# A change to a kernel

A Trainium2 kernel in raw Bass. Each change is traced through the code before it is run; then its result is given, and at the end why.

## The inputs

From the reference program:

~~~python
D_MODEL = 1024
BATCH = 1
SEQ = 256
DEPTH = 2
DEC_BATCH = 8
DEC_SEQ = 1
PAST_LEN = 1024
PAGE_SIZE = 128
N_A_LAYERS = DEPTH // 2
N_B_LAYERS = DEPTH - N_A_LAYERS
CHUNK = 128
D_SGU = 2 * D_MODEL
SGU_GROUPS = 8
SGU_GROUP_DIM = D_SGU // SGU_GROUPS
N_HEADS = 16
QK_NOPE_DIM = 128
QK_ROPE_DIM = 64
V_HEAD_DIM = 128
Q_LORA_RANK = 384
KV_LORA_RANK = 256
ROPE_THETA = 10000.0
D_FF = -(-8 * D_MODEL // (3 * 256)) * 256
ATTN_SCALE = (QK_NOPE_DIM + QK_ROPE_DIM) ** -0.5
EPS = 1e-6
Q_BLOCK = 128
kernel_name = "yoco_chunk_sgu_mla_decoder_step"
_drawn_inputs = setup_inputs
def setup_inputs(seed: int = 0) -> dict:
    key = jax.random.key(seed)
    ks = jax.random.split(key, 26)
    f32 = jnp.float32
    def w(k, shape, fan_in):
        return jax.random.normal(k, shape, f32) * fan_in ** -0.5
    def gain(k, shape):
        return 1.0 + 0.05 * jax.random.normal(k, shape, f32)
    n_pages = PAST_LEN // PAGE_SIZE
    n_used = DEC_BATCH * n_pages
    n_phys = n_used + max(1, n_used // 4)
    perm = jax.random.permutation(ks[3], n_phys)[:n_used]
    page_table = perm.reshape(DEC_BATCH, n_pages).astype(jnp.int32)
    return {
        "x_prompt": jax.random.normal(ks[0], (BATCH, SEQ, D_MODEL), f32),
        "x_sample": jax.random.normal(ks[1], (DEC_BATCH, DEC_SEQ, D_MODEL), f32),
        "cache_kv_latent": jax.random.normal(ks[2], (n_phys, PAGE_SIZE, KV_LORA_RANK), f32),
        "cache_k_rope": jax.random.normal(ks[4], (n_phys, PAGE_SIZE, QK_ROPE_DIM), f32),
        "page_table": page_table,
        "norm_mix": gain(ks[5], (DEPTH, D_MODEL)),
        "sgu_w_in": w(ks[6], (N_A_LAYERS, D_MODEL, 2 * D_SGU), D_MODEL),
        "sgu_v_norm": gain(ks[7], (N_A_LAYERS, D_SGU)),
        "sgu_w_s": 0.5 * w(ks[8], (N_A_LAYERS, SGU_GROUPS, CHUNK, CHUNK), CHUNK),
        "sgu_b_s": 1.0 + 0.1 * jax.random.normal(ks[9], (N_A_LAYERS, SGU_GROUPS, CHUNK), f32),
        "sgu_w_out": w(ks[10], (N_A_LAYERS, D_SGU, D_MODEL), D_SGU),
        "norm_ffn": gain(ks[11], (DEPTH, D_MODEL)),
        "ffn_w_in": w(ks[12], (DEPTH, D_MODEL, 2 * D_FF), D_MODEL),
        "ffn_w_out": w(ks[13], (DEPTH, D_FF, D_MODEL), D_FF),
        "kv_norm": gain(ks[14], (D_MODEL,)),
        "w_dkv": w(ks[15], (D_MODEL, KV_LORA_RANK + QK_ROPE_DIM), D_MODEL),
        "kv_latent_norm": gain(ks[16], (KV_LORA_RANK,)),
        "w_uk": w(ks[17], (KV_LORA_RANK, N_HEADS, QK_NOPE_DIM), KV_LORA_RANK),
        "w_uv": w(ks[18], (KV_LORA_RANK, N_HEADS, V_HEAD_DIM), KV_LORA_RANK),
        "w_dq": w(ks[19], (N_B_LAYERS, D_MODEL, Q_LORA_RANK), D_MODEL),
        "q_norm": gain(ks[20], (N_B_LAYERS, Q_LORA_RANK)),
        "w_uq": w(ks[21], (N_B_LAYERS, Q_LORA_RANK, N_HEADS * (QK_NOPE_DIM + QK_ROPE_DIM)), Q_LORA_RANK),
        "w_o": w(ks[22], (N_B_LAYERS, N_HEADS * V_HEAD_DIM, D_MODEL), N_HEADS * V_HEAD_DIM),
        "final_norm": gain(ks[23], (D_MODEL,)),
    }
def setup_inputs(seed=0):
    import zlib
    import numpy as np
    out = dict(_drawn_inputs(seed))
    spreads = {}
    factors = {'q_norm': 8.0}
    for name, (base, spread) in spreads.items():
        noise = np.random.default_rng([zlib.crc32(name.encode()), seed]).standard_normal(out[name].shape)
        drawn = base * np.exp(spread * noise) if base else spread * noise
        out[name] = __import__('jax').numpy.asarray(drawn.astype(out[name].dtype))
    for name, factor in factors.items():
        out[name] = (out[name] * factor).astype(out[name].dtype)
    return out
~~~

## The kernel

This version passes the check below. Parts that the changes do not touch are left out, as marked.

~~~python
from contextlib import ExitStack
import numpy as np
import concourse.bass as bass
from concourse import mybir
F32 = mybir.dt.float32
F32R = mybir.dt.float32r
I32 = mybir.dt.int32
ACT = mybir.ActivationFunctionType
ALU = mybir.AluOpType
AX = mybir.AxisListType.X
P = 128
D = 1024
NP_, NS = 256, 8
T = NP_ + NS
# ... lines 15 to 17 left out
GROUPS = 8
FF = 2816
KF = FF // P
H = 16
PAIRS = H // 2
LAT, ROPE, NOPE = 256, 64, 128
KL = LAT // P
# ... lines 25 to 31 stand in the diff
PAST = 1024
THETA = 10000.0
BLK = 8
SLAB = BLK * P
RING = 4
AHEAD = 3
BANKS = 4
FO = 3
STAGES = {}
_s = _n = 0
for _name, _chunks, _slabs in (("v", KS, KS), ("u", KS, KS), ("so", KD, 2 * KD), ("fi0", 2 * KF, 2 * KF),
                               ("fo0", KD, FO * KD), ("dq", KQ, KQ), ("kv", 4, 4), ("hd", 8 * PAIRS, 2 * PAIRS),
# ... lines 44 to 48 left out
NORMS = [("mix0", D, KD), ("v", DS, KS), ("ffn0", D, KD), ("mix1", D, KD), ("q", QR, KQ), ("lat", LAT, KL),
# ... lines 50 to 53 left out
STEPS = 5
def wait(eng, sem, c, i=0, k=0):
    if isinstance(i, int):
        if c + k * i > 0:
# ... lines 58 to 64 stand in the diff
            return c.enter_context(nc.sbuf_tensor(name, shape, dt))
        def sem(name):
            return ctx.enter_context(nc.semaphore(name))
        ps = ctx.enter_context(nc.psum_tensor("ps", [P, 8, 512], F32))
# ... lines 69 to 74 left out
        ident = sb("ident", [P, P])
        ones = sb("ones", [P, P])
        Ra = sb("Ra", [P, T])
        Rb = sb("Rb", [P, T])
        Rc = sb("Rc", [P, T])
        ms = sb("ms", [P, T])
        yr = sb("yr", [P, T])
        yy = sb("yy", [P, T])
        acc = sb("acc", [P, T])
        sq = sb("sq", [P, 2, T])
        tt = sb("tt", [P, 3, T])
# ... lines 86 to 88 left out
        gl = sb("gl", [P, KL, 1])
        gq = sb("gq", [P, KQ, 1])
        tab = sb("tab", [1, NS * PAGES], I32)
        G = {"mix0": 0, "mix1": 1, "ffn0": 2, "ffn1": 3, "kv": 4, "final": 5}
# ... lines 93 to 99 stand in the diff
            wshi = sb("wshi", [P, GROUPS, P], F32R, a)
            wslo = sb("wslo", [P, GROUPS, P], F32R, a)
            bsb = sb("bsb", [P, GROUPS, P], c=a)
            ws00 = sb("ws00", [P, GROUPS, 1], c=a)
            vn = sb("vn", [P, 2, NP_], c=a)
            vs = sb("vs", [P, KS, NS], c=a)
# ... lines 106 to 112 left out
        with ExitStack() as f:
# ... lines 114 to 116 left out
        uvhi = sb("uvhi", [P, H * KL, P], F32R)
        uvlo = sb("uvlo", [P, H * KL, P], F32R)
        cT = sb("cT", [P, KL, T])
        kr = sb("kr", [P, T])
# ... lines 121 to 130 stand in the diff
        rih = sb("rih", [P, 2, 2])
        ohi = sb("ohi", [P, H, T], F32R)
        olo = sb("olo", [P, H, T], F32R)
# ... lines 134 to 140 stand in the diff
            with ExitStack() as b1:
                uvraw = sb("uvraw", [P, H * KL, P], c=b1)
            with ExitStack() as b2:
                qnhi = sb("qnhi", [P, 2, T], F32R, b2)
                qnlo = sb("qnlo", [P, 2, T], F32R, b2)
                qrhi = sb("qrhi", [P, T], F32R, b2)
# ... lines 147 to 174 stand in the diff
        psum_read = sem("psum_read")
        sq_done, acc_done, sum_done, root_done, norm_step, rms_ready = map(
            sem, ("sq_done", "acc_done", "sum_done", "root_done", "norm_step", "rms_ready"))
        xhi_done, xlo_done = map(sem, ("xhi_done", "xlo_done"))
        gelu_done, wshi_done, wslo_done, vn_done, vs_done, vt_done, vthi_done, vtlo_done = map(
            sem, ("gelu_done", "wshi_done", "wslo_done", "vn_done", "vs_done", "vt_done", "vthi_done", "vtlo_done"))
        mix_done, mixr_done, mbs_done, gt_done, ghi_done, glo_done = map(
            sem, ("mix_done", "mixr_done", "mbs_done", "gt_done", "ghi_done", "glo_done"))
        silu_done, act_done, ahi_done, alo_done = map(sem, ("silu_done", "act_done", "ahi_done", "alo_done"))
        cqhi_done, cqlo_done, rope_step, kr_done, krz_done, krhi_done, krlo_done = map(
            sem, ("cqhi_done", "cqlo_done", "rope_step", "kr_done", "krz_done", "krhi_done", "krlo_done"))
        c_done, cthi_done, ctlo_done, cn_done, cnhi_done, cnlo_done, cns_done, rcs_done, uvhi_done, uvlo_done = map(
            sem, ("c_done", "cthi_done", "ctlo_done", "cn_done", "cnhi_done", "cnlo_done", "cns_done", "rcs_done",
                  "uvhi_done", "uvlo_done"))
        q_done, qnhi_done, qnlo_done, qr_done, qrhi_done, qrlo_done, qlhi_done, qs_done = map(
            sem, ("q_done", "qnhi_done", "qnlo_done", "qr_done", "qrhi_done", "qrlo_done", "qlhi_done", "qs_done"))
        sc_done, sm_done, max_done, nm_done, exp_done, ri_done, pn_done, pt_done, pthi_done, ptlo_done = map(
            sem, ("sc_done", "sm_done", "max_done", "nm_done", "exp_done", "ri_done", "pn_done", "pt_done",
# ... lines 193 to 211 stand in the diff
            sp.dma_start(h[:], xT.rearrange("(k p) t -> p k t", p=P)).then_inc(h_in, 16)
            sp.dma_start(gn[:].rearrange("p g k o -> p (g k o)"), gains).then_inc(gains_in, 16)
            def load(c, i=0, k=0):
                wait(sp, lo_ready, c - RING + 1, i, k)
                sp.dma_start(raw[:, c % RING, :], w_stream[i * k + c if k else c]).then_inc(raw_ready[c % RING], 16)
            for c in range(RING):
                load(c)
            sp.dma_start(tab[:], table).then_inc(tab_in, 16)
            first = (STAGES["wo"][0] + AHEAD + RING) // RING
            with sp.Fori(1, first) as i:
                for c in range(RING):
                    load(c, i, RING)
            done = first * RING
            for c in range(done, STAGES["wo"][0] + AHEAD + RING):
# ... lines 226 to 243 stand in the diff
            with sp.Fori(0, (SLABS - done) // RING) as i:
                for c in range(RING):
                    load(done + c, i, RING)
            for c in range(done + (SLABS - done) // RING * RING, SLABS):
                load(c)
            for m in range(0, KD, 2):
                sp.wait_ge(y_done, m + 2)
                sp.dma_start(y_out[:, m:m + 2, :], h[:, m:m + 2, :]).then_inc(y_saved, 16)
            sp.wait_ge(y_saved, 16 * KD // 2)
        @block.gpsimd
        def _(pool):
            pool.dma_start(gv[:].rearrange("p k o -> p (k o)"), v_gain).then_inc(sgu_in, 16)
# ... lines 256 to 260 left out
            pool.dma_start(gl[:].rearrange("p k o -> p (k o)"), lat_gain).then_inc(rope_in, 16)
            pool.dma_start(gq[:].rearrange("p k o -> p (k o)"), q_gain).then_inc(rope_in, 16)
            pool.memset(ones[:], 1.0).then_inc(const_done, 1)
            pool.memset(eps[:], EPS).then_inc(const_done, 1)
            pool.memset(ident[:], 0.0).then_inc(const_done, 1)
            pool.memset(mask[:], 0.0).then_inc(const_done, 1)
            pool.memset(masks[:], 0.0).then_inc(const_done, 1)
            pool.wait_ge(const_done, 5)
            pool.affine_select(out=ident[:], in_=ident[:], compare_op=ALU.not_equal, fill=1.0, base=0,
                               pattern=[[-1, P]], channel_multiplier=1).then_inc(const_done, 1)
            for at in (0, 2 * P):
                pool.affine_select(out=mask[:, at:at + P], in_=mask[:, at:at + P], compare_op=ALU.is_ge, fill=NEG,
# ... lines 273 to 279 stand in the diff
                               pattern=[[0, GROUPS], [1, P]], channel_multiplier=-1).then_inc(wsm_done, 1)
            pool.wait_ge(vs_done, KS)
            pool.dma_start(v_out, vs[:]).then_inc(v_saved, 16)
            wait(pool, slab_used, STAGES["dq"][0])
            pool.dma_start(uvraw[:], w_uv).then_inc(uv_in, 16)
            pool.wait_ge(c_done, KL)
# ... lines 286 to 291 stand in the diff
        def _(act):
            def split(c, i=0, k=0):
                if isinstance(i, int) and c + k * i >= SLABS:
# ... lines 295 to 297 left out
                act.activation(whi[:, c % RING, :], raw[:, c % RING, :], ACT.Copy).then_inc(hi_ready, 1)
            def square(q, m, src, i=0, k=0):
                wait(act, acc_done, ACC0[q] + m - 1, i, k)
                act.activation(sq[:, m % 2, :], src, ACT.Square).then_inc(sq_done, 1)
            def root(name):
# ... lines 303 to 305 left out
                act.activation(yr[:], ps[:, 4, 0:T], ACT.Sqrt, bias=eps[:, 0:1],
                               scale=1.0 / NORMS[q][1]).then_inc(root_done, 1)
            def prepare(name, m, i=0, k=0):
                at = i * k + m if k else m
# ... lines 310 to 312 left out
                act.activation(xhi[:, at, :], h[:, at, :], ACT.Copy,
                               scale=gn[:, G[name], at, :]).then_inc(xhi_done, 1)
                if name == "mix1":
                    act.activation(x2hi[:, at, :], h[:, at, :], ACT.Copy,
                                   scale=gn[:, G["kv"], at, :]).then_inc(xhi_done, 1)
# ... lines 318 to 420 left out
            def pair(p, i=0, k=0, q=True, back=True):
                hd = lambda e: 2 * p + e
                n = HD_N + 8 * p
                if back:
                    for e in range(2):
                        wait(act, nm_done, hd(e) - 1, i, 2 * k)
                        for part, (lo, hi_) in enumerate(((0, P), (P, 3 * P))):
                            act.activation(pr[:, e, lo:hi_], pr[:, e, lo:hi_], ACT.Exp, bias=nmh[:, e, part:part + 1],
                                           accum_out=rsh[:, e, part:part + 1]).then_inc(exp_done, 1)
# ... lines 430 to 456 left out
                if back:
                    for e in range(2):
                        wait(act, uv_done, hd(e) - 1, i, 2 * k)
                        act.activation(ohi[:, i * (2 * k) + (hd(e) - 2) if k else hd(e) - 2, 0:NP_], ps[:, 6 + e, 0:NP_],
                                       ACT.Copy).then_inc(ohi_done, 1)
            act.wait_ge(cn_done, 2)
            act.activation(cNhi[:].rearrange("p a b -> p (a b)"), ps[:, 6, :], ACT.Copy).then_inc(cnhi_done, 1)
            act.wait_ge(uv_in, 16)
            act.activation(uvhi[:], uvraw[:], ACT.Copy).then_inc(uvhi_done, 1)
            pair(0, back=False)
            pair(1)
            with act.Fori(0, PAIRS // 2 - 1) as i:
# ... lines 469 to 494 stand in the diff
            residual("wo", "ffn1", 2, 4, KD)
            ffn_in(1)
            residual("fo1", "final", FO, 4, KD)
            root("final")
        @block.vector
        def _(dve):
            def lo_of(out, full, hi):
                return dve.tensor_tensor(out, full, hi.bitcast(F32), ALU.subtract)
            def split(c, i=0, k=0):
                if isinstance(i, int) and c + k * i >= SLABS:
# ... lines 505 to 528 left out
            def prepare(name, m, i=0, k=0):
                at = i * k + m if k else m
# ... lines 531 to 612 left out
            def residual(stage, name, per, unroll):
                s0, n0 = STAGES[stage]
                def chunk(m, i, k):
                    at = i * k + m if k else m
# ... lines 617 to 661 left out
            for d in range(KQ):
                dve.wait_ge(slab_used, s0 + d + 1)
                scaled(tt[:, d, :], n0 + d, Ra)
# ... lines 665 to 667 left out
                dve.scalar_tensor_tensor(out=cqlo[:, d, :], in0=tt[:, d, :], scalar=gq[:, d, :],
                                         in1=cqhi[:, d, :].bitcast(F32), op0=ALU.mult,
                                         op1=ALU.subtract).then_inc(cqlo_done, 1)
            s0, n0 = STAGES["kv"]
            for e in range(2):
# ... lines 673 to 679 stand in the diff
                    scaled(cT[:, e, :], n0 + e, Ra)
                    split(s0 + e + AHEAD)
                    if e == 0:
                        inverse_root("q", Rb)
                    add_square(NQ["lat"], e)
                else:
                    scaled(tt[:, e - KL, :], n0 + e, Ra)
                    split(s0 + e + AHEAD)
            dve.wait_ge(psum_read, n0 + 4)
            dve.tensor_tensor(tt[:, 0, :], tt[:, 0, :], cosb[:], ALU.mult).then_inc(rope_step, 1)
            dve.tensor_tensor(tt[:, 1, :], tt[:, 1, :], sinb[:], ALU.mult).then_inc(rope_step, 1)
# ... lines 691 to 712 left out
            def pair(p, i=0, k=0, q=True, back=True):
                hd = lambda e: 2 * p + e
# ... lines 715 to 733 left out
                if q:
                    split(HD_S + 2 * p + AHEAD, i, 2 * k)
                    for e in range(2):
                        wait(dve, q_done, 6 * p + e + 1, i, 6 * k)
                        scaled(tt[:, e, :], n + e, Rb)
                    for e in range(2):
                        wait(dve, qnhi_done, hd(e) + 1, i, 2 * k)
                        lo_of(qnlo[:, e, :], tt[:, e, :], qnhi[:, e, :]).then_inc(qnlo_done, 1)
                    wait(dve, q_done, 6 * p + 3, i, 6 * k)
                    scaled(tt[:, 2, :], n + 2, ms)
                    wait(dve, q_done, 6 * p + 4, i, 6 * k)
                    scaled(sq[:, 0, :], n + 3, yy)
                    wait(dve, psum_read, n + 4, i, 8 * k)
                    dve.tensor_tensor(sq[:, 1, :], tt[:, 2, :], sq[:, 0, :], ALU.add).then_inc(qr_done, 1)
# ... lines 748 to 754 stand in the diff
                        wait(dve, pthi_done, hd(e) - 1, i, 2 * k)
                        lo_of(ptlo[:, e, :], ps[:, 6 + e, 0:3 * P], pthi[:, e, :]).then_inc(ptlo_done, 1)
                if q:
                    for e in range(2):
                        for c in range(KL):
                            bank = (n + 4 + 2 * e + c) % BANKS
                            wait(dve, qlhi_done, 4 * p + 2 * e + c + 1, i, 4 * k)
                            dve.tensor_copy(qsl[:, c, :, i * (2 * k) + hd(e) if k else hd(e)],
                                            ps[:, bank, NP_:T]).then_inc(qs_done, 1)
                            lo_of(qllo[:, e, c, :], ps[:, bank, 0:T], qlhi[:, e, c, :]).then_inc(psum_read, 1)
                if back:
                    for e in range(2):
                        wait(dve, olhi_done, hd(e) - 1, i, 2 * k)
                        lo_of(ollo[:, e].rearrange("p c k -> p (c k)"), ps[:, 6 + e, :],
# ... lines 769 to 771 left out
                if back:
                    for e in range(2):
                        wait(dve, ohi_done, hd(e) - 1, i, 2 * k)
                        at = i * (2 * k) + (hd(e) - 2) if k else hd(e) - 2
                        lo_of(olo[:, at, 0:NP_], ps[:, 6 + e, 0:NP_], ohi[:, at, 0:NP_]).then_inc(olo_done, 1)
            pair(0, back=False)
            pair(1)
            with dve.Fori(0, PAIRS // 2 - 1) as i:
# ... lines 780 to 829 stand in the diff
            residual("wo", "ffn1", 2, 4)
            ffn_in(1)
            residual("fo1", "final", FO, 4)
            inverse_root("final", Ra)
            for m in range(KD):
                dve.scalar_tensor_tensor(out=h[:, m, :], in0=h[:, m, :], scalar=gn[:, G["final"], m, :], in1=Ra[:],
                                         op0=ALU.mult, op1=ALU.mult).then_inc(y_done, 1)
        @block.tensor
        def _(pe):
# ... lines 839 to 842 left out
            def main(c, n, blocks, rhs, i=0, ks=0, kn=0, ready=None):
                wait(pe, psum_read, n - BANKS + 1, i, kn)
                out = ps[:, n % BANKS, 0:T]
                for b in range(blocks):
# ... lines 847 to 852 left out
                    last = passes(out, whi[:, s % RING, w], wlo[:, s % RING, w], *rhs(b), b == 0, b == blocks - 1)
# ... lines 854 to 871 left out
            def mix(u_, i):
                slot = u_ % 2
# ... lines 874 to 876 left out
                for a in range(2):
                    last = passes(ps[:, 7, a * P:a * P + P], vthi[:, slot, a, :], vtlo[:, slot, a, :],
                                  wshi[:, g, :], wslo[:, g, :], True, True)
                last.then_inc(mix_done, 1)
            def u_chunk(u_, i):
                first = isinstance(i, int) and u_ == 0
# ... lines 883 to 956 left out
            def scores(p, i=0, k=0):
                wait(pe, qrlo_done, p + 1, i, k)
                for e in range(2):
                    wait(pe, psum_read, HD_N + 8 * p + 6 + 2 * e, i, 8 * k)
                    wait(pe, sm_done, 2 * p + e - 1, i, 2 * k)
                    for lo, width, q0 in ((0, P, 0), (P, 2 * P, P)):
# ... lines 963 to 967 left out
                        last = passes(out, qrhi[:, qs], qrlo[:, qs], krzhi[:, e, 0:width], krzlo[:, e, 0:width],
                                      False, True)
                    last.then_inc(sc_done, 1)
            def turn(p, i=0, k=0):
                for e in range(2):
                    hd = 2 * p - 2 + e
                    wait(pe, pn_done, 2 * hd + 2, i, 4 * k)
                    wait(pe, olo_done, hd - 1, i, 2 * k)
                    for b in range(3):
                        last = pe.transpose(ps[:, 6 + e, b * P:b * P + P], pr[:, e, b * P:b * P + P], ident[:])
                    last.then_inc(pt_done, 1)
            def attend(p, i=0, k=0):
                for e in range(2):
                    wait(pe, ptlo_done, 2 * p - 1 + e, i, 2 * k)
                    for c in range(KL):
# ... lines 983 to 985 left out
                        last = passes(ps[:, 6 + e, c * NP_ + P:(c + 1) * NP_], cNhi[:, 1, w], cNlo[:, 1, w],
# ... lines 987 to 989 left out
            for kb in range(2):
                for c in range(KL):
                    last = pe.transpose(ps[:, 6, kb * LAT + c * P:kb * LAT + c * P + P], cT[:, c, kb * P:kb * P + P], ident[:])
            last.then_inc(cn_done, 1)
            for c in range(KL):
                last = pe.transpose(ps[0:NS, 7, c * P:c * P + P], cT[:, c, NP_:T], ident[:])
            last.then_inc(cn_done, 1)
            pe.wait_ge(cqlo_done, KQ)
            def out_of_latent(p, i=0, k=0):
                for e in range(2):
                    hd = 2 * p - 2 + e
                    wait(pe, ollo_done, hd + 1, i, 2 * k)
                    for c in range(KL):
                        last = passes(ps[:, 6 + e, 0:NP_], uvhi[:, 2 * hd + c, :], uvlo[:, 2 * hd + c, :],
# ... lines 1004 to 1013 left out
            for p in range(1, PAIRS):
# ... lines 1015 to 1018 left out
                scores(p)
                out_of_latent(p)
            turn(PAIRS)
# ... lines 1022 to 1085 stand in the diff
                    last = passes(ps[:, 0, hd * NS:hd * NS + NS], uvhi[:, 2 * hd + c, :], uvlo[:, 2 * hd + c, :],
                                  olshi[:, c, hd, :], olslo[:, c, hd, :], c == 0, c == KL - 1)
            last.then_inc(uvs_done, 1)
            pe.wait_ge(olos_done, 1)
# ... lines 1090 to 1092 left out
def _slabs(w, per_chunk):
    K, M = w.shape
    w = w.reshape(K // P, P, M // P, P).transpose(2, 0, 1, 3)
# ... lines 1096 to 1099 left out
def _rope_columns(w):
    half = ROPE // 2
    return w, np.concatenate([w[..., half:], w[..., :half]], axis=-1)
def kernel(**inputs):
# ... lines 1104 to 1111 left out
        both = np.stack([_slabs(w[:, :FF], 1), _slabs(w[:, FF:], 1)], axis=1)
# ... lines 1113 to 1128 left out
    w_stream = np.concatenate(parts, axis=0)
    assert w_stream.shape[0] == SLABS
    rows = lambda g: np.ascontiguousarray(g.reshape(-1, P).T)
    gains = np.stack([x["norm_mix"][0], x["norm_mix"][1], x["norm_ffn"][0], x["norm_ffn"][1], x["kv_norm"],
# ... lines 1133 to 1136 left out
    cos, sin = np.cos(angle).astype(f32), np.sin(angle).astype(f32)
    arrays = {
        "xT": np.concatenate([x["x_prompt"].reshape(NP_, D), x["x_sample"].reshape(NS, D)]).T,
        "w_stream": w_stream,
        "w_uv": x["w_uv"].reshape(KL, P, H, P).transpose(1, 2, 0, 3).reshape(P, H * KL, P),
        "gains": gains.reshape(6, KD, P).transpose(2, 0, 1).reshape(P, 6 * KD),
        "v_gain": rows(x["sgu_v_norm"][0]),
        "lat_gain": rows(x["kv_latent_norm"]),
        "q_gain": rows(x["q_norm"][0]),
        "wsT": x["sgu_w_s"][0].transpose(2, 0, 1),
        "ws00_in": np.broadcast_to(x["sgu_w_s"][0][:, 0, 0], (P, GROUPS)),
# ... lines 1148 to 1154 stand in the diff
    outs = {"y_out": (P, KD, T), "c_out": (P, KL, T), "kr_out": (ROPE, T), "v_out": (P, KS, NS)}
    nc = bacc.Bacc("TRN2", target_bir_lowering=False, num_devices=1)
    args = [nc.dram_tensor(k, a.shape, mybir.dt.from_np(a.dtype), kind="ExternalInput").ap() for k, a in arrays.items()]
    args += [nc.dram_tensor(k, shape, F32, kind="ExternalOutput").ap() for k, shape in outs.items()]
    build(nc, *args)
    r = run(nc, [arrays], core_ids=[0]).results[0]
    def tokens(a):
        return np.ascontiguousarray(a.transpose(2, 1, 0).reshape(a.shape[2], -1))
    y, c, v = tokens(r["y_out"]), tokens(r["c_out"]), tokens(r["v_out"])
    krot = np.ascontiguousarray(r["kr_out"].T)
    return (y[:NP_][None], y[NP_:][:, None], c[:NP_][None], krot[:NP_][None], c[NP_:][:, None], krot[NP_:][:, None],
            v[None, :, None])
~~~

## The check

Each version is built for the chip and then run in the instruction-level simulator with its race detector on. The run must end, and the outputs must be finite and agree with the reference within bounds. A version can fail by a data race, a semaphore race, a deadlock, NaN or inf, wrong values, a read of memory that it has not written, or a refusal by the build. The simulator fills memory that was never written with NaN and refuses most reads of bytes that still belong to an earlier tile. The race detector takes semaphore waits and drains, with what follows from them, as order. Queue order serves between TensorE's matmuls and transposes, except in the row-tile case below; on another engine it does not order a compute instruction's write after an earlier compute instruction's read, whatever the distance. It also counts as data races, when nothing orders them, two engines on one PSUM bank and 32-partition quadrant, reads included; two matmuls from different row tiles of one tiling mode into one bank and quadrant; and two Pool instructions in which different Q7 cores both read or both write the same 16 partitions, the cores being counted from each operand's start partition. A wait on an engine's compute instruction covers its earlier compute instructions. Most reads of SBUF or PSUM bytes last written under another tensor's name are refused, padding included.

## Change 1, to the kernel above

~~~diff
--- before.py
+++ after.py
@@ -25,7 +25,8 @@
 QR = 384
 KQ = QR // P
 PAGES, PHYS = 8, 80
-ROW = LAT + ROPE
+KEYT = LAT + ROPE
+HALF = PAGES // 2
 SCALE = float((NOPE + ROPE) ** -0.5)
 EPS = 1e-6
 NEG = -3.0e38
@@ -58,7 +59,7 @@
             eng.wait_ge(sem, c + k * i)
     else:
         eng.wait_ge(sem, i * k + c if k else c)
-def build(nc, xT, w_stream, w_uv, gains, v_gain, lat_gain, q_gain, wsT, ws00_in, bs, cosT, sinT, cache, table,
+def build(nc, xT, w_stream, w_uv, gains, v_gain, lat_gain, q_gain, wsT, ws00_in, bs, cosT, sinT, keysT, rows, table,
           y_out, c_out, kr_out, v_out):
     with ExitStack() as ctx:
         def sb(name, shape, dt=F32, c=ctx):
@@ -93,7 +94,7 @@
         cosb = sb("cosb", [P, T])
         sinb = sb("sinb", [P, T])
         mask = sb("mask", [P, 3 * P])
-        masks = sb("masks", [NS, NS, H])
+        masks = sb("masks", [H, NS, NS])
         with ExitStack() as a:
             v = sb("v", [P, KS, T], c=a)
             wsraw = sb("wsraw", [P, GROUPS, P], c=a)
@@ -121,10 +122,12 @@
         cThi = sb("cThi", [P, KL, NP_], F32R)
         cTlo = sb("cTlo", [P, KL, NP_], F32R)
         cNs = sb("cNs", [NS, LAT])
-        cNhi = sb("cNhi", [P, 2, LAT], F32R)
-        cNlo = sb("cNlo", [P, 2, LAT], F32R)
-        krzhi = sb("krzhi", [P, 2, NP_], F32R)
-        krzlo = sb("krzlo", [P, 2, NP_], F32R)
+        with ExitStack() as n:
+            cNhi = sb("cNhi", [P, 2, LAT], F32R, n)
+            cNlo = sb("cNlo", [P, 2, LAT], F32R, n)
+            krzhi = sb("krzhi", [P, 2, NP_], F32R, n)
+            krzlo = sb("krzlo", [P, 2, NP_], F32R, n)
+        rows0 = sb("rows0", [P, PAGES, LAT])
         mxh = sb("mxh", [P, 2, 2])
         nmh = sb("nmh", [P, 2, 2])
         rsh = sb("rsh", [P, 2, 2])
@@ -134,7 +137,7 @@
         x2hi = ohi[:, 0:KD, :]
         x2lo = olo[:, 0:KD, :]
         qsl = sb("qsl", [P, KL, NS, H])
-        qsr = sb("qsr", [P, NS, H])
+        qsr = sb("qsr", [P, 2, NS, H])
         with ExitStack() as b:
             cqhi = sb("cqhi", [P, KQ, T], F32R, b)
             cqlo = sb("cqlo", [P, KQ, T], F32R, b)
@@ -147,28 +150,38 @@
                 qrlo = sb("qrlo", [P, T], F32R, b2)
                 qlhi = sb("qlhi", [P, 2, KL, T], F32R, b2)
                 qllo = sb("qllo", [P, 2, KL, T], F32R, b2)
+                b2_end = sb("b2_end", [P, 1], c=b2)
                 pr = sb("pr", [P, 2, 3 * P], c=b2)
         pthi = xhi[:, 4:7, :].rearrange("p a b -> p (a b)")[:, 0:6 * P].rearrange("p (e k) -> p e k", e=2)
         ptlo = xlo[:, 4:7, :].rearrange("p a b -> p (a b)")[:, 0:6 * P].rearrange("p (e k) -> p e k", e=2)
         olhi = xhi[:, 0:4, :].rearrange("p a b -> p (a b)")[:, 0:8 * P].rearrange("p (e c k) -> p e c k", e=2, c=KL)
         ollo = xlo[:, 0:4, :].rearrange("p a b -> p (a b)")[:, 0:8 * P].rearrange("p (e c k) -> p e c k", e=2, c=KL)
-        NPG = PAGES + 1
-        page = sb("page", [P, 2, PAGES, ROW])
-        pgL = sb("pgL", [P, PAGES, KL, P])
-        pgR = sb("pgR", [ROPE, PAGES, P])
-        ss = sb("ss", [P, NPG, H])
-        pp = sb("pp", [P, NPG, H])
-        pm = sb("pm", [P, H])
-        psm = sb("psm", [P, H])
-        mxc = sb("mxc", [H, 1])
-        dg = sb("dg", [H, H])
-        ri = sb("ri", [P, H])
-        ols = tt[:, 0:1, 0:KL * H * NS].rearrange("p a (c h s) -> p (a c) h s", c=KL, h=H)
+        kt = sb("kt", [P, 2, PAGES, KEYT])
+        pr_end = sb("pr_end", [P, 2 * 3 * P + P // 2])
+        rows1 = sb("rows1", [P, PAGES, LAT])
+        row_of = (rows0, rows1)
+        qf = sb("qf", [P, 2, 4, H])
+        nm = sb("nm", [H, 2, 1])
+        rs = sb("rs", [H, 2, 3])
+        rt = sb("rt", [H, 2, 1])
+        ri = sb("ri", [H, 2, 1])
+        mxs = sb("mxs", [H, 2, 1])
+        mxn = sb("mxn", [H, NS, 1])
+        nsc = sb("nsc", [H, NS, NS])
+        probs = (sq[0:H].rearrange("p a t -> p (a t)")[:, 0:HALF * P],
+                 tt[0:H].rearrange("p a t -> p (a t)")[:, 0:HALF * P])
+        probs_new = tt[0:H].rearrange("p a t -> p (a t)")[:, HALF * P:HALF * P + NS]
+        pT = yr[:, 0:PAGES * H].rearrange("p (g h) -> p g h", g=PAGES)
+        pT_new = yr[0:NS, PAGES * H:(PAGES + 1) * H]
+        os_ = (ms[0:H, 0:LAT], yy[0:H, 0:LAT])
+        ns_row = tt[0:NS, 2, 0:NS * H]
+        ols = Rc[:, 0:NS * KL * H].rearrange("p (s x) -> p s x", s=NS)
         olshi = xhi[:, 7:8, 0:KL * H * NS].rearrange("p a (c h s) -> p (a c) h s", c=KL, h=H)
         olslo = xlo[:, 7:8, 0:KL * H * NS].rearrange("p a (c h s) -> p (a c) h s", c=KL, h=H)
         raw_ready = [sem(f"raw_ready{r}") for r in range(RING)]
         h_in, gains_in, sgu_in, rope_in, uv_in, tab_in = map(sem, ("h_in", "gains_in", "sgu_in", "rope_in", "uv_in", "tab_in"))
-        page_ready = [sem(f"page_ready{r}") for r in range(2)]
+        keys_ready = [sem(f"keys_ready{r}") for r in range(2)]
+        rows_ready = [sem(f"rows_ready{r}") for r in range(2)]
         v_saved, ckr_saved, y_saved = map(sem, ("v_saved", "ckr_saved", "y_saved"))
         const_done, wsm_done = map(sem, ("const_done", "wsm_done"))
         hi_ready, lo_ready, slab_used = map(sem, ("hi_ready", "lo_ready", "slab_used"))
@@ -193,19 +206,19 @@
                   "pthi_done", "ptlo_done"))
         pv_done, olhi_done, ollo_done, uv_done, ohi_done, olo_done = map(
             sem, ("pv_done", "olhi_done", "ollo_done", "uv_done", "ohi_done", "olo_done"))
-        tr_done, ev_act, ev_dve, ssc_done, ssr_done, pm_done, mxt_done, mxc_done, dg_done, mxb_done = map(
-            sem, ("tr_done", "ev_act", "ev_dve", "ssc_done", "ssr_done", "pm_done", "mxt_done", "mxc_done",
-                  "dg_done", "mxb_done"))
-        sub_done, sexp_done, psm_done, ssum_done, sri_done, spv_done, ols_done, olshi_done, olslo_done = map(
-            sem, ("sub_done", "sexp_done", "psm_done", "ssum_done", "sri_done", "spv_done", "ols_done", "olshi_done",
-                  "olslo_done"))
+        snT_done, snr_done, snt_done, nsc_done, mxn_done, qsr_done, qf_done = map(
+            sem, ("snT_done", "snr_done", "snt_done", "nsc_done", "mxn_done", "qsr_done", "qf_done"))
+        ssc_done, mxs_done, snm_done, sexp_done, srt_done, sri_done, spt_done, ptc_done, spv_done, os_done = map(
+            sem, ("ssc_done", "mxs_done", "snm_done", "sexp_done", "srt_done", "sri_done", "spt_done", "ptc_done",
+                  "spv_done", "os_done"))
+        olt_done, ols_done, olshi_done, olslo_done = map(sem, ("olt_done", "ols_done", "olshi_done", "olslo_done"))
         uvs_done, ohis_done, olos_done, y_done = map(sem, ("uvs_done", "ohis_done", "olos_done", "y_done"))
         X0 = {"mix0": 0, "ffn0": KD, "mix1": 2 * KD, "ffn1": 4 * KD}
         HD_S, HD_N = STAGES["hd"]
-        def turned(b):
-            if b < 4:
-                return (pgL[:, 2 * b:2 * b + 2].rearrange("p a c k -> p (a c k)"), ps[:, b, :])
-            return (pgR[:, 4 * (b - 4):4 * (b - 4) + 4].rearrange("p a k -> p (a k)"), ps[0:ROPE, b, :])
+        def pages_of(e, t, i, out, source, ready):
+            for g in range(PAGES):
+                at = e.value_load(tab[0:1, bass.ds(i * (2 * PAGES) + (t * PAGES + g), 1)], min_val=0, max_val=PHYS - 1)
+                e.dma_start(out[:, g, :], source[at]).then_inc(ready, 16)
         block = ctx.enter_context(nc.Block())
         @block.sync
         def _(sp):
@@ -226,18 +239,15 @@
                 load(c)
             done = STAGES["wo"][0] + AHEAD + RING
             sp.wait_ge(tab_in, 16)
-            wait(sp, olo_done, H)
-            def load_pages(t, i):
-                wait(sp, spv_done, t - 1, i, 2)
-                for g in range(PAGES):
-                    at = sp.value_load(tab[0:1, bass.ds(i * (2 * PAGES) + (t * PAGES + g), 1)],
-                                       min_val=0, max_val=PHYS - 1)
-                    sp.dma_start(page[:, t, g, :], cache[at]).then_inc(page_ready[t], 16)
+            sp.wait_ge(sc_done, H)
+            def load_keys(t, i):
+                wait(sp, ssc_done, t - 1, i, 2)
+                pages_of(sp, t, i, kt[:, t], keysT, keys_ready[t])
             for t in range(2):
-                load_pages(t, 0)
+                load_keys(t, 0)
             with sp.Fori(1, NS // 2) as i:
                 for t in range(2):
-                    load_pages(t, i)
+                    load_keys(t, i)
             while done % RING:
                 load(done)
                 done += 1
@@ -273,7 +283,7 @@
                                    base=0, pattern=[[-1, P]], channel_multiplier=1).then_inc(const_done, 1)
             for sign in (1, -1):
                 pool.affine_select(out=masks[:], in_=masks[:], compare_op=ALU.is_ge, fill=NEG, base=0,
-                                   pattern=[[-sign, NS], [0, H]], channel_multiplier=sign).then_inc(const_done, 1)
+                                   pattern=[[-sign, NS], [sign, NS]], channel_multiplier=0).then_inc(const_done, 1)
                 pool.wait_ge(const_done, 9 if sign == 1 else 10)
             pool.wait_ge(sgu_in, 64)
             pool.affine_select(out=wsraw[:], in_=wsraw[:], compare_op=ALU.is_ge, fill=0.0, base=0,
@@ -286,6 +296,16 @@
             pool.dma_start(c_out, cT[:]).then_inc(ckr_saved, 16)
             pool.wait_ge(kr_done, 1)
             pool.dma_start(kr_out, kr[0:ROPE, :]).then_inc(ckr_saved, 16)
+            pool.wait_ge(tab_in, 16)
+            def load_rows(t, i):
+                wait(pool, spv_done, t - 1, i, 2)
+                pages_of(pool, t, i, row_of[t], rows, rows_ready[t])
+            pool.wait_ge(pv_done, H)
+            for t in range(2):
+                load_rows(t, 0)
+            with pool.Fori(1, NS // 2) as i:
+                for t in range(2):
+                    load_rows(t, i)
             pool.wait_ge(v_saved, 16)
             pool.wait_ge(ckr_saved, 32)
         @block.scalar
@@ -469,26 +489,29 @@
                 for p in (2, 3):
                     pair(p, i, 2)
             pair(PAIRS, q=False)
-            def sample(t, i, new=True, back=True):
-                if new:
-                    for b in (0, 2, 4):
-                        wait(act, tr_done, 6 * t + b + 1, i, 12)
-                        evacuate(act, b).then_inc(ev_act, 1)
-                if back:
-                    wait(act, sub_done, t, i, 2)
-                    wait(act, spv_done, t - 1, i, 2)
-                    act.activation(pp[:], ss[:], ACT.Exp).then_inc(sexp_done, 1)
-            def evacuate(e, b):
-                out, src = turned(b)
-                return e.activation(out, src, ACT.Copy)
+            def exponentials(t, i):
+                wait(act, snm_done, t + 1, i, 2)
+                wait(act, spt_done, t, i, 2)
+                for half in range(2):
+                    act.activation(probs[half], ps[0:H, 2 * t + half, :], ACT.Exp, bias=nm[:, t, :], scale=SCALE,
+                                   accum_out=rs[:, t, half:half + 1]).then_inc(sexp_done, 1)
+                act.activation(probs_new, nsc[:, i * 2 + t, :], ACT.Exp, bias=nm[:, t, :], scale=SCALE,
+                               accum_out=rs[:, t, 2:3]).then_inc(sexp_done, 1)
+            def take_out(t, i):
+                o = t % 2
+                wait(act, olt_done, t + 1, i, 2)
+                act.activation(ols[:, i * 2 + t, :], ps[:, 7, o * KL * H:(o + 1) * KL * H],
+                               ACT.Copy).then_inc(ols_done, 1)
             for t in range(2):
-                sample(t, 0, back=t > 0)
+                exponentials(t, 0)
             with act.Fori(1, NS // 2) as i:
                 for t in range(2):
-                    sample(t, i)
-            sample(NS, 0, new=False)
+                    exponentials(t, i)
+                    take_out(t - 2, i)
+            take_out(NS - 2, 0)
+            take_out(NS - 1, 0)
             act.wait_ge(ols_done, NS)
-            act.activation(olshi, ols, ACT.Copy).then_inc(olshi_done, 1)
+            act.activation(olshi, ols.rearrange("p s (c h) -> p c h s", c=KL), ACT.Copy).then_inc(olshi_done, 1)
             act.wait_ge(uvs_done, 1)
             act.activation(ohi[:, :, NP_:T], ps[:, 0, 0:H * NS].rearrange("p (a b) -> p a b", a=H),
                            ACT.Copy).then_inc(ohis_done, 1)
@@ -673,7 +696,7 @@
                 other = slice(64 * (1 - e), 64 * (1 - e) + 64)
                 dve.memset(krzhi[other, e, :].bitcast(F32), 0.0).then_inc(krz_done, 1)
                 dve.memset(krzlo[other, e, :].bitcast(F32), 0.0).then_inc(krz_done, 1)
-            dve.memset(qsr[ROPE:P], 0.0).then_inc(qs_done, 1)
+            dve.memset(qsr[ROPE:P, 0], 0.0).then_inc(qs_done, 1)
             for e in range(4):
                 dve.wait_ge(slab_used, s0 + e + 1)
                 if e < KL:
@@ -748,7 +771,7 @@
                     wait(dve, qrhi_done, p + 1, i, k)
                     lo_of(qrlo[:], sq[:, 1, :], qrhi[:]).then_inc(qrlo_done, 1)
                     for e in range(2):
-                        dve.tensor_copy(qsr[0:ROPE, :, i * (2 * k) + hd(e) if k else hd(e)],
+                        dve.tensor_copy(qsr[0:ROPE, 0, :, i * (2 * k) + hd(e) if k else hd(e)],
                                         sq[64 * e:64 * e + 64, 1, NP_:T]).then_inc(qs_done, 1)
                 if back:
                     for e in range(2):
@@ -780,50 +803,58 @@
                 for p in (2, 3):
                     pair(p, i, 2)
             pair(PAIRS, q=False)
-            dve.memset(ss[:, PAGES, :], NEG).then_inc(ssr_done, 1)
-            dve.wait_ge(ssr_done, 1)
-            def sample(t, i, new=True, back=True):
-                if new:
-                    for b in (1, 3, 5):
-                        wait(dve, tr_done, 6 * t + b + 1, i, 12)
-                        out, src = turned(b)
-                        dve.tensor_copy(out, src).then_inc(ev_dve, 1)
-                if back:
-                    wait(dve, mxt_done, t, i, 2)
-                    dve.tensor_reduce(mxc[:], ps[0:H, 7, 0:P], AX, ALU.max).then_inc(mxc_done, 1)
-                    wait(dve, mxc_done, t, i, 2)
-                    dve.tensor_scalar(dg[:], ident[0:H, 0:H], mxc[:, 0:1], None, ALU.mult).then_inc(dg_done, 1)
-                    wait(dve, mxb_done, t, i, 2)
-                    dve.tensor_tensor(ss[:], ss[:], ps[:, 7, P:P + H].unsqueeze(1).broadcast_to([P, NPG, H]),
-                                      ALU.subtract).then_inc(sub_done, 1)
-                    wait(dve, sexp_done, t, i, 2)
-                    dve.tensor_reduce(psm[:], pp[:].rearrange("p g a -> p a g"), AX, ALU.add).then_inc(psm_done, 1)
-                    wait(dve, ssum_done, t, i, 2)
-                    dve.reciprocal(ri[:], ps[:, 7, P + H:P + 2 * H]).then_inc(sri_done, 1)
-                    wait(dve, sri_done, t, i, 2)
-                    wait(dve, spv_done, t, i, 2)
-                    dve.tensor_tensor(ols[:, :, :, i * 2 + t - 1],
-                                      ps[:, 6, 256:256 + KL * H].rearrange("p (c a) -> p c a", c=KL),
-                                      ri[:].unsqueeze(1).broadcast_to([P, KL, H]), ALU.mult).then_inc(ols_done, 1)
-                if new:
-                    wait(dve, ssc_done, t + 1, i, 2)
-                    if back:
-                        dve.memset(ss[:, PAGES, :], NEG).then_inc(ssr_done, 1)
-                        wait(dve, ssr_done, 3 * t + 1, i, 6)
-                    dve.tensor_scalar(ss[:, 0:PAGES, :].rearrange("p g a -> p (g a)"), ps[:, 6, 0:PAGES * H], SCALE, None,
-                                      ALU.mult).then_inc(ssr_done, 1)
-                    dve.scalar_tensor_tensor(out=ss[0:NS, PAGES, :], in0=ps[0:NS, 6, PAGES * H:NPG * H], scalar=SCALE,
-                                             in1=masks[:, i * 2 + t, :], op0=ALU.mult, op1=ALU.add).then_inc(ssr_done, 1)
-                    wait(dve, ssr_done, 3 * t + 3, i, 6)
-                    dve.tensor_reduce(pm[:], ss[:].rearrange("p g a -> p a g"), AX, ALU.max).then_inc(pm_done, 1)
-            for t in range(2):
-                sample(t, 0, back=t > 0)
+            dve.wait_ge(qs_done, 6 * PAIRS + 1)
+            dve.memset(qsr[0:ROPE, 1], 0.0).then_inc(qsr_done, 1)
+            dve.tensor_copy(qsr[ROPE:P, 1], qsr[0:ROPE, 0]).then_inc(qsr_done, 1)
+            dve.wait_ge(snT_done, 1)
+            dve.tensor_copy(ns_row, ps[0:NS, 4, 0:NS * H]).then_inc(snr_done, 1)
+            dve.wait_ge(snt_done, 1)
+            dve.tensor_tensor(nsc[:].rearrange("p a b -> p (a b)"), ps[0:H, 5, 0:NS * NS],
+                              masks[:].rearrange("p a b -> p (a b)"), ALU.add).then_inc(nsc_done, 1)
+            dve.wait_ge(nsc_done, 1)
+            dve.tensor_reduce(mxn[:].rearrange("p a b -> p (a b)"), nsc[:], AX, ALU.max).then_inc(mxn_done, 1)
+            dve.wait_ge(mxn_done, 1)
+            dve.wait_ge(qsr_done, 2)
+            def queries_of(t, i):
+                wait(dve, ssc_done, t - 1, i, 2)
+                at = i * 2 + t
+                dve.tensor_copy(qf[:, t, 0:KL, :], qsl[:, :, at, :]).then_inc(qf_done, 1)
+                dve.tensor_copy(qf[:, t, KL:4, :], qsr[:, :, at, :]).then_inc(qf_done, 1)
+            def maximum(t, i):
+                o = t % 2
+                wait(dve, ssc_done, t + 1, i, 2)
+                dve.tensor_reduce(mxs[:, o, :], ps[0:H, 2 * o:2 * o + 2, :].rearrange("p b k -> p (b k)"), AX,
+                                  ALU.max).then_inc(mxs_done, 1)
+                wait(dve, mxs_done, t + 1, i, 2)
+                dve.tensor_scalar(nm[:, o, :], mxs[:, o, :], mxn[:, i * 2 + t, :], -SCALE, ALU.max, ALU.mult).then_inc(snm_done, 1)
+            def rest(t, i):
+                o = t % 2
+                wait(dve, spt_done, t + 1, i, 2)
+                wait(dve, spv_done, t, i, 2)
+                dve.tensor_copy(pT, ps[:, 5, 0:PAGES * H].rearrange("p (g h) -> p g h", g=PAGES)).then_inc(ptc_done, 1)
+                dve.tensor_copy(pT_new, ps[0:NS, 5, PAGES * H:(PAGES + 1) * H]).then_inc(ptc_done, 1)
+                dve.tensor_reduce(rt[:, o, :], rs[:, o, :], AX, ALU.add).then_inc(srt_done, 1)
+                wait(dve, srt_done, t + 1, i, 2)
+                dve.reciprocal(ri[:, o, :], rt[:, o, :]).then_inc(sri_done, 1)
+                wait(dve, sri_done, t + 1, i, 2)
+                wait(dve, spv_done, t + 1, i, 2)
+                dve.tensor_scalar(os_[o], ps[0:H, 6, o * LAT:(o + 1) * LAT], ri[:, o, :], None,
+                                  ALU.mult).then_inc(os_done, 1)
+            queries_of(0, 0)
+            queries_of(1, 0)
+            maximum(0, 0)
             with dve.Fori(1, NS // 2) as i:
-                for t in range(2):
-                    sample(t, i)
-            sample(NS, 0, new=False)
+                queries_of(0, i)
+                maximum(-1, i)
+                rest(-2, i)
+                queries_of(1, i)
+                maximum(0, i)
+                rest(-1, i)
+            maximum(NS - 1, 0)
+            rest(NS - 2, 0)
+            rest(NS - 1, 0)
             dve.wait_ge(olshi_done, 1)
-            lo_of(olslo, ols, olshi).then_inc(olslo_done, 1)
+            lo_of(olslo, ols.rearrange("p s (c h) -> p c h s", c=KL), olshi).then_inc(olslo_done, 1)
             dve.wait_ge(ohis_done, 1)
             lo_of(olo[:, :, NP_:T], ps[:, 0, 0:H * NS].rearrange("p (a b) -> p a b", a=H),
                   ohi[:, :, NP_:T]).then_inc(olos_done, 1)
@@ -1022,64 +1053,71 @@
             attend(PAIRS)
             out_of_latent(PAIRS)
             pe.wait_ge(qs_done, 6 * PAIRS + 1)
-            def turn_pages(t, i, slot):
-                wait(pe, page_ready[slot], 16 * PAGES * (t // 2 + 1), i, 16 * PAGES)
-                wait(pe, ev_act, 3 * t, i, 6)
-                wait(pe, ev_dve, 3 * t, i, 6)
-                for b in range(4):
-                    for z in range(4):
-                        last = pe.transpose(ps[:, b, z * P:z * P + P],
-                                            page[:, slot, 2 * b + z // 2, z % 2 * P:z % 2 * P + P], ident[:])
-                    last.then_inc(tr_done, 1)
+            new = slice(NP_, T)
+            for c in range(KL):
+                pe.matmul(ps[0:NS, 4, 0:NS * H], cT[:, c, new], qsl[:, c].rearrange("p s h -> p (s h)"), start=c == 0,
+                          stop=False)
+            pe.matmul(ps[0:NS, 4, 0:NS * H], kr[:, new], qsr[:, 0].rearrange("p s h -> p (s h)"), start=False,
+                      stop=True).then_inc(snT_done, 1)
+            pe.wait_ge(snr_done, 1)
+            for s in range(NS):
+                last = pe.transpose(ps[0:H, 5, s * NS:(s + 1) * NS], ns_row[:, s * H:(s + 1) * H], ident[0:NS, 0:NS])
+            last.then_inc(snt_done, 1)
+            def sample_scores(t, i):
+                wait(pe, qf_done, 2 * t + 2, i, 4)
+                wait(pe, keys_ready[t], 16 * PAGES, i, 16 * PAGES)
+                wait(pe, sexp_done, 3 * t - 3, i, 6)
                 for b in range(2):
-                    for z in range(4):
-                        last = pe.matmul(ps[0:ROPE, 4 + b, z * P:z * P + P], page[:, slot, 4 * b + z, LAT:ROW], ident[:],
-                                         start=True, stop=True)
-                    last.then_inc(tr_done, 1)
-            def sample_scores(t, i):
-                s = i * 2 + t
-                wait(pe, ev_act, 3 * t + 3, i, 6)
-                wait(pe, ev_dve, 3 * t + 3, i, 6)
-                wait(pe, ols_done, t - 1, i, 2)
-                wait(pe, pm_done, t, i, 2)
+                    g = slice(HALF * b, HALF * b + HALF)
+                    out = ps[0:H, 2 * t + b, :].rearrange("p (g k) -> p g k", g=HALF)
+                    for c in range(KL):
+                        pe.matmul(out, qf[:, t, c, :], kt[:, t, g, c * P:(c + 1) * P], start=c == 0, stop=False)
+                    for z in range(2):
+                        last = pe.matmul(out[:, :, z * ROPE:(z + 1) * ROPE], qf[:, t, KL + z, :], kt[:, t, g, LAT:KEYT],
+                                         start=False, stop=z == 1)
+                last.then_inc(ssc_done, 1)
+            def turned(out, src, first):
+                if first:
+                    return pe.matmul(out, src, ident[0:H, 0:H], start=True, stop=True)
+                return pe.transpose(out, src, ident[0:H, 0:H])
+            def turn_probs(t, i):
+                wait(pe, sexp_done, 3 * t + 3, i, 6)
+                if isinstance(i, int) and t == 0:
+                    pe.wait_ge(nsc_done, 1)
+                wait(pe, ptc_done, 2 * t, i, 4)
                 for g in range(PAGES):
-                    out = ps[:, 6, g * H:g * H + H]
-                    for c in range(KL):
-                        pe.matmul(out, pgL[:, g, c, :], qsl[:, c, s, :], start=c == 0, stop=False)
-                    pe.matmul(out, pgR[:, g, :], qsr[0:ROPE, s, :], start=False, stop=True)
-                out = ps[0:NS, 6, PAGES * H:NPG * H]
+                    turned(ps[:, 5, g * H:(g + 1) * H], probs[g // HALF][:, g % HALF * P:(g % HALF + 1) * P], g == 0)
+                pe.transpose(ps[0:NS, 5, PAGES * H:(PAGES + 1) * H], probs_new, ident[0:H, 0:H]).then_inc(spt_done, 1)
+            def sample_attend(t, i):
+                o = t % 2
+                wait(pe, rows_ready[o], 16 * PAGES * (t // 2 + 1), i, 16 * PAGES)
+                wait(pe, ptc_done, 2 * t + 2, i, 4)
+                wait(pe, os_done, t - 1, i, 2)
+                out = ps[0:H, 6, o * LAT:(o + 1) * LAT]
+                for g in range(PAGES):
+                    pe.matmul(out, pT[:, g, :], row_of[o][:, g, :], start=g == 0, stop=False)
+                pe.matmul(out, pT_new, cNs[:], start=False, stop=True).then_inc(spv_done, 1)
+            def turn_out(t, i):
+                wait(pe, os_done, t + 1, i, 2)
                 for c in range(KL):
-                    pe.matmul(out, cT[:, c, NP_:T], qsl[:, c, s, :], start=c == 0, stop=False)
-                pe.matmul(out, kr[:, NP_:T], qsr[:, s, :], start=False, stop=True).then_inc(ssc_done, 1)
-            def sample_max(t, i):
-                wait(pe, pm_done, t, i, 2)
-                pe.transpose(ps[0:H, 7, 0:P], pm[:], ident[:]).then_inc(mxt_done, 1)
-                wait(pe, dg_done, t, i, 2)
-                pe.matmul(ps[:, 7, P:P + H], ones[0:H, :], dg[:], start=True, stop=True).then_inc(mxb_done, 1)
-            def sample_attend(t, i, slot):
-                wait(pe, psm_done, t, i, 2)
-                pe.matmul(ps[:, 7, P + H:P + 2 * H], ones[:], psm[:], start=True, stop=True).then_inc(ssum_done, 1)
-                for c in range(KL):
-                    out = ps[:, 6, 256 + c * H:256 + c * H + H]
-                    w = slice(c * P, c * P + P)
-                    for g in range(PAGES):
-                        pe.matmul(out, page[:, slot, g, w], pp[:, g, :], start=g == 0, stop=False)
-                    last = pe.matmul(out, cNs[:, w], pp[0:NS, PAGES, :], start=False, stop=True)
-                last.then_inc(spv_done, 1)
-            def sample(t, i, back=True):
-                turn_pages(t, i, t % 2)
-                if back:
-                    sample_max(t, i)
-                sample_scores(t, i)
-                if back:
-                    sample_attend(t, i, (t - 1) % 2)
-            for t in range(2):
-                sample(t, 0, back=t > 0)
+                    at = (t % 2 * KL + c) * H
+                    last = turned(ps[:, 7, at:at + H], os_[t % 2][:, c * P:(c + 1) * P], c == 0)
+                last.then_inc(olt_done, 1)
+            sample_scores(0, 0)
+            sample_scores(1, 0)
+            turn_probs(0, 0)
+            sample_attend(0, 0)
             with pe.Fori(1, NS // 2) as i:
                 for t in range(2):
-                    sample(t, i)
-            sample_max(NS, 0)
-            sample_attend(NS, 0, 1)
+                    sample_scores(t, i)
+                    turn_probs(t - 1, i)
+                    turn_out(t - 2, i)
+                    sample_attend(t - 1, i)
+            turn_probs(NS - 1, 0)
+            turn_out(NS - 2, 0)
+            sample_attend(NS - 1, 0)
+            pe.wait_ge(ols_done, NS - 2)
+            turn_out(NS - 1, 0)
             pe.wait_ge(olslo_done, 1)
             for hd in range(H):
                 for c in range(KL):
@@ -1148,7 +1186,10 @@
         "bs": np.broadcast_to(x["sgu_b_s"][0].reshape(-1), (P, GROUPS * P)),
         "cosT": np.concatenate([cos] * 4),
         "sinT": np.concatenate([-sin, sin] * 2),
-        "cache": np.concatenate([x["cache_kv_latent"], x["cache_k_rope"]], axis=-1),
+        "keysT": np.concatenate(
+            [x["cache_kv_latent"].reshape(PHYS, P, KL, P).transpose(0, 3, 2, 1).reshape(PHYS, P, LAT),
+             x["cache_k_rope"].reshape(PHYS, 2, P // 2, ROPE).transpose(0, 1, 3, 2).reshape(PHYS, P, ROPE)], axis=-1),
+        "rows": x["cache_kv_latent"],
         "table": x["page_table"].reshape(1, NS * PAGES),
     }
     arrays = {k: np.ascontiguousarray(a) for k, a in arrays.items()}
~~~

### Trace

**1. Hunks.**
- Constants: `KEYT` = 320, `HALF` = 4; `build` takes `keysT`, `rows`; `masks` becomes [H, NS, NS].
- `cNhi/cNlo/krzhi/krzlo` move into scope `n`; `rows0` follows it.
- `qsr` gains a dim of 2; `b2_end` [P,1] goes before `pr`.
- New `kt`, `pr_end`, `rows1`, `qf`, `nm`, `rs`, `nsc`; views on `sq`, `tt`, `yr`, `ms`, `yy`, `Rc`; new semaphores.
- SP loads keys after `sc_done` H; Pool loads rows after `pv_done` H and builds new masks.
- ACT, DVE and PE sample phases are rewritten, on banks 0–3 (scores), 4, 5, 6, 7.
- Host: `keysT`, `rows`.

**2. `kt` aliasing.** `kt` is the first tensor after scope `b` closes, so it reuses those bytes. Per partition: `cqhi`+`cqlo` 2×3168 = 6336; `qnhi`+`qnlo` 4224; `qrhi`+`qrlo` 2112; `qlhi`+`qllo` 8448; total 21120 before `pr`. `kt` = 2×8×320×4 = 20480. Does `kt` reach `pr`, still live after the last scores? 20480 < 21120, so it stops inside `qllo`. PE reads of these tensors end with the matmul that raises `sc_done` to 16. DVE's last read of `qlhi` increments `psum_read`; for p=7, e=1 `scores` waits HD_N+56+6+2 = HD_N+64, the final count. DVE's reads of `qrhi` and `qnhi` come earlier on that engine. `pr_end` is 832×4 = 3328 bytes, covering 20480–23808, while `pr` starts at 21124 or later and ends at 24196 or later. `rows1` therefore overlaps the tail of `pr`, and is loaded after `pv_done` H, behind the last `turn` (the increment's line is left out).

**3. `rows0` aliasing.** 8192 bytes over `cNhi`, `cNlo`, `krzhi`, `krzlo` (4×2048). The last readers are `scores` and `attend` on PE; `pool.wait_ge(pv_done, H)` precedes the loads. Growth in space: `rows0` is free, `kt`+`pr_end`+`rows1` = 32000 against `page`+`pgL`+`pgR` = 32768. No growth.

**4. DMA semaphores.** Keys of sample s (slot t) wait `ssc_done` ≥ s−1, meaning scores of s−2 have finished; PE waits `keys_ready[t]` ≥ 128(i+1), the full count, and the next batch cannot start until those scores end. Rows: loads wait `spv_done` ≥ s−1. `sample_attend(-1, i)` waits 128×0+128i on slot 1: i=1 gives 128 for sample 1; `sample_attend(7,0)` gives 512. The counts match.

**5. New-token scores.** PE's order with numbers: `snT` matmuls into bank 4 after `qs_done` 49, then transposes into `ps[0:16, 5, 0:64]` after `snr_done`. DVE reaches `ns_row` after `pair(PAIRS)`, and `snr_done` therefore covers DVE's final `olo_done`, hence ACT's last `ohi` read of banks 6, 7. Earlier prompt scores in banks 4/5 were read by DVE before the `pn_done` that `turn(PAIRS)` waits on. The masks keep b−a ≥ 0 and a−b ≥ 0: the diagonal, as required.

**6. Score banks.** `sample_scores` for s waits `sexp_done` ≥ 3s−3: exponentials of s−2 done, which followed `snm_done` and so DVE's max read. DVE's `maximum(s)` reads after `ssc_done` s+1; ACT reads after `snm_done` s+1. PE, DVE, ACT take a bank pair in turn. Group flags: c=0 has `start` over a whole bank, the rope matmuls add onto set bits. Rope layout: partition z·64+r holds keys z·64+k, and `qsr[:, z]` is zero in the other half; `qsr_done` 2 and `qs_done` 49 are waited before `queries_of`. Correct values.

**7. `probs`, `nm`, `rs`.** Exp(s) waits `spt_done` ≥ s, so transposes of s−1 have read `probs`. `nm[o]` for s is rewritten after `ssc_done` s+1, which implies exp(s−2). Does exp(s) overwrite `rs[o]` before `rest(s−2)` reduces it? DVE order: q0, q1, max0, q2, max1, rest0, q3, max2, rest1, …, q7, max6, rest5, max7, rest6, rest7. rest0 precedes max2, and `snm_done` 3 covers it. `probs_new` (columns 512–520 of `tt`) lies below `ns_row` (528 onward).

**8. Bank 5 and `pT`.** `turn_probs(s)` waits `ptc_done` ≥ 2s; `rest(s)` waits `spt_done` s+1 and `spv_done` s before overwriting `pT`. For s=0, `nsc_done` 1 closes the `nsc` read. Bank 5 alternates cleanly.

**9. Bank 6.** PE order: sc0, sc1, tp0, att0, sc2, tp1, to0, att1, sc3, tp2, to1, att2, …, sc7, tp6, to5, att6, tp7, to6, att7, to7. `sample_attend(s)` waits `os_done` ≥ s−1, but the other half of bank 6, same quadrant, is read by `rest(s−1)`. Is that a collision? `turn_out(s−1)` stands just before it and waits `os_done` ≥ s: to0 waits 1 before att1, to6 waits 7 before att7. The read is finished.

**10. `os_`.** `rest(s)` rewrites `os_[o]` after `spv_done` s+1; att(s) follows to(s−2) on PE, so the wait covers that read.

**11. Bank 7.** `turn_out(s)` writes `ps[:, 7, …]`, columns 0–31 for even s and 32–63 for odd s, all 128 partitions. `take_out(s)` on ACT reads its half after `olt_done` s+1. The Trainium skill, PSUM — Partial Sum Buffer, states that two engines on one bank and quadrant collide even on disjoint columns. So `turn_out(s+1)` must be ordered after `take_out(s)`. ACT order: e0, e1, e2, tk0, e3, tk1, e4, tk2, e5, tk3, e6, tk4, e7, tk5, tk6, tk7.
- to1 follows tp2, whose wait is `3*t+3+6i` with t=0, i=1: `sexp_done` ≥ 9, exponentials of sample 2. tk0 is issued after e2, so this wait does not cover it.
- to1's own wait is `os_done` ≥ 2: `rest(1)`, which depends on `spt_done` 2, `spv_done` 2 and max2. `spv_done` 2 is att1, after to0, with no ACT step later than e1 behind it. Earlier PE waits (sc3: `sexp_done` ≥ 6) reach no further.
- tk0 waits `olt_done` 1 only; to1 raises 2.

Neither side orders the other: tk0 reads bank 7 columns 0–31 while to1 may write 32–63. The same gap stands at every trip: to3 against tk2 (covered only up to e4).

**12. Last trips.** to6 follows tp7 (`sexp_done` ≥ 24), and tk5 comes after e7: unordered. `pe.wait_ge(ols_done, NS - 2)` = 6 covers tk5, guarding only the address reuse of the odd half; tk6 stays unordered with to7.

**13. Remaining places.** No cycle shows: tk0 needs to0, which needs rest0 and att0, all ahead of anything waiting on e3; max7 needs sc7, which needs e5. `olshi` waits `ols_done` 8 and `ols` columns (c, h) match the transposed layout. The copy `qsr[ROPE:P, 1]` from partitions 0–63 has the form of a single-input quadrant shift; whether register-indexed pointer scalars such as `mxn[:, i * 2 + t, :]` build, the Trainium skill does not say.

**14. Weighing.** Aliasing, DMA counts, values and banks 0–6 close on printed waits. Bank 7 does not: PE's `turn_out` of sample 1 and ACT's `take_out` of sample 0 touch one bank and all four quadrants with no wait chain between them, and this missing order holds on every schedule and recurs on each sample. A build refusal of a new operand is possible but not shown. The version is expected to fail with a PSUM bank conflict on bank 7.

Verdict before the run: it fails with a data race (chance of passing: 7 in 100).

### Result

The version failed with a data race.

~~~text
PsumBankConflict: PSUM bank conflict (core 0): PE WRITE(ps) and the earlier Activation READ(ps) both use PSUM bank 7, partitions 0-31, and nothing orders them: the earlier instruction is Activation instruction #472 and engine PE is only synchronized with Activation instructions through #471.
Prior Instruction I-2396 : ACT Activation out=[dt.float32@Rc_set:R[Activation_tmp_2394][[264, 128], [1, 32]]] in=[dt.float32@ps_set+3584:[[4096, 128], [1, 32]], 0, 1, 0] func=ActivationFunctionType.Copy  update:S[ols_done]++1
Current Instruction I-7951 :  PE Matmult wait:S[os_done]>=R[PE_tmp_7903] out=[dt.float32@ps_set+3616:[[4096, 128], [1, 16]]] in=[dt.float32@ident_set:[[128, 16], [1, 16]], dt.float32@yy_set:[[264, 16], [1, 128]]] start_tensor_calc=True stop_tensor_calc=True tile_size=(32, 128) tile_position=(0, 0) 
~~~

## Trying a fix

Step 11 found it, and step 12 its last trips. I-2396 is `take_out`, reading bank 7 from 3584; I-7951 is `turn_out` from `yy`, writing at 3616 behind `os_done` only. PE is synchronized through Activation #471; the read is #472. Each `turn_out` needs the previous sample's `ols_done`.

~~~diff
--- before.py
+++ after.py
@@ -1099,4 +1099,5 @@
                 pe.matmul(out, pT_new, cNs[:], start=False, stop=True).then_inc(spv_done, 1)
             def turn_out(t, i):
+                wait(pe, ols_done, t, i, 2)
                 wait(pe, os_done, t + 1, i, 2)
                 for c in range(KL):
~~~

Sample s now waits for `ols_done` ≥ s, so every earlier read of bank 7 precedes its write, the last trips included. No cycle appears: `take_out(s - 1)` needs `turn_out(s - 1)` and exponentials through s + 1, which `turn_probs(s + 1)` already awaited (for s = 7 through e7). The zero count at s = 0 resembles `rest(-2, i)`. No space changes. Values and later phases, never reached, are the remaining risk. Chance of passing: 88 in 100.

The patched version passed the check.

The pass confirms that bank 7 lacked an order from `take_out` to the next `turn_out`, and that the later phases and values hold in the simulator; the patched version was not run on a chip. The patch cures the fault in every trip. It gives up PE turning one sample while ACT copies out the one before, an overlap the rule forbids. `pe.wait_ge(ols_done, NS - 2)` is now redundant.

## Why change 1 failed

The Trainium skill, PSUM — Partial Sum Buffer, decides it: two engines on one bank and quadrant collide even on disjoint columns. Before the change only DVE read bank 7 in the sample phase, and each PE write there waited on a DVE step behind the last read: `pm_done`, `dg_done` or `psm_done`. The change made ACT the reader, but its `turn_out` waits only on DVE's new `os_done`, which does not stand behind ACT's `take_out` of the sample before.

On a chip, an overlap in time would, by that page, end with status 1004 and mostly wrong reads (not run).

The trace in hindsight. Step 11 decided it, and it holds. Step 12's pairs at the last trips are the same fault and are closed by the same wait.

Step 13's doubt about a build refusal is settled, since the version was built and ran. The patched version keeps the `kt`, `rows0` and `rows1` aliasing, which supports steps 2 and 3 in the simulator only.

Steps 2 and 3 rested on the left-out increment of `pv_done`. Step 5 placed the prompt scores in banks 4/5 without a printed line and did not flag it.

To carry over. When a change double-buffers results in two column ranges of one PSUM bank on a shared 32-partition quadrant, check that the TensorE write of sample s+1 waits, directly or through a chain, on the other engine's read of sample s; write out the reader's queue order to see whether that read comes before or after the increment waited on.
